# A change to a kernel

A Trainium2 kernel in raw Bass. Each change is traced through the code before it is run; then its result is given, and at the end why.

## The inputs

From the reference program:

~~~python
D_MODEL = 1024
BATCH = 1
SEQ = 256
DEPTH = 2
CHUNK = 64
N_A_LAYERS = DEPTH // 2
N_B_LAYERS = DEPTH - N_A_LAYERS
GMLP_BLOCK = 128
GMLP_WIDTH = D_MODEL
GMLP_GROUPS = 8
GMLP_GROUP_DIM = GMLP_WIDTH // GMLP_GROUPS
N_HEADS = 16
HEAD_DIM = D_MODEL // N_HEADS
LEFT_CHUNKS = 8
BAND = (LEFT_CHUNKS + 1) * CHUNK
PAD = LEFT_CHUNKS * CHUNK
REL_CLIP = 128
REL_SIZE = 2 * REL_CLIP + 1
D_FF = ((8 * D_MODEL // 3 + 127) // 128) * 128
CONV_WIDTH = 3
EPS = 1e-6
NEG_INF = -1e30
PLE_DIM = 256
SB_HEADS = 8
SB_HEAD_DIM = 64
SB_WIDTH = SB_HEADS * SB_HEAD_DIM
RW_HEADS = 8
RW_HEAD_DIM = 64
RW_WIDTH = RW_HEADS * RW_HEAD_DIM
RW_DECAY_LORA = 64
RW_AAA_LORA = 64
RW_GATE_LORA = 160
RW_GN_EPS = 64e-5
RW_IN = 3 * RW_WIDTH + RW_DECAY_LORA + RW_AAA_LORA + RW_GATE_LORA
HYB_IN = 3 * SB_WIDTH + RW_IN
HYB_OUT = SB_WIDTH + RW_WIDTH
MLA_HEADS = 16
MLA_NOPE = 64
MLA_ROPE = 32
MLA_V = 64
MLA_Q_RANK = 384
MLA_KV_RANK = 256
MLA_DOWN = MLA_Q_RANK + MLA_KV_RANK + MLA_ROPE
def setup_inputs(seed=0):
    out = dict(first_inputs(seed))
    for name, value in second_inputs(seed + 1).items():
        if name != "x":
            out[name + "_2"] = value
    return out
def setup_inputs(seed=0):
    import zlib
    import numpy as np
    out = dict(_drawn_inputs(seed))
    spreads = {}
    factors = {'a_v_norm_g': 5.007,
     'a_b_s': 7.592,
     'kv_norm_g': 8.0,
     'b_norm_g': 8.0,
     'f_conv_b': 5.26,
     'ffn_conv_b_2': 8.0,
     'ple_gate_norm_2': 5.866,
     'rw_a0_2': 4.227,
     'rw_k_k_2': 2.999,
     'rw_ln_w_2': 3.168,
     'rw_ln_b_2': 8.0,
     'mla_q_norm_2': 8.0,
     'mla_kv_norm_2': 5.198}
    for name, (base, spread) in spreads.items():
        noise = np.random.default_rng([zlib.crc32(name.encode()), seed]).standard_normal(out[name].shape)
        drawn = base * np.exp(spread * noise) if base else spread * noise
        out[name] = __import__('jax').numpy.asarray(drawn.astype(out[name].dtype))
    for name, factor in factors.items():
        out[name] = (out[name] * factor).astype(out[name].dtype)
    return out
~~~

## The kernel

This version passes the check below. Parts that the changes do not touch are left out, as marked.

~~~python
from contextlib import ExitStack
import numpy as np
import concourse.bass as bass
from concourse import mybir
F32 = mybir.dt.float32
F32R = mybir.dt.float32r
I32 = mybir.dt.int32
ALU = mybir.AluOpType
ACT = mybir.ActivationFunctionType
AX_X = mybir.AxisListType.X
P = 128
T = 256
D = 1024
KD = D // P
FF = 2816
KF = FF // P
# ... lines 17 to 22 left out
NEG = -1e30
HCON = 6 * 128 + 6 * 64
HEADS = 16
# ... lines 26 to 29 left out
MLA_SCALE = 96 ** -0.5
# ... lines 31 to 40 left out
_VECS = [("a_norm", 8), ("a_vnorm", 8), ("kv_norm", 8), ("b_norm", 8), ("f_norm0", 8), ("f_norm1", 8),
# ... lines 42 to 46 left out
         ("q_norm", 3), ("c_norm", 2), ("fin2", 8),
         ("eps", 1), ("gn_eps", 1), ("freq", 1), ("turn", 1), ("phase", 1), ("ln256", 1)]
VC, NV = {}, 0
for _name, _n in _VECS:
    VC[_name] = NV
# ... lines 52 to 58 stand in the diff
        def sem(name):
            return ctx.enter_context(nc.semaphore(name))
        def sb(name, shape, dt=F32, where=ctx):
            return where.enter_context(nc.sbuf_tensor(name, shape, dt))
        raw = [sb(f"raw{i}", [P, CHUNK]) for i in range(RING)]
        w_hi = [sb(f"w_hi{i}", [P, CHUNK], F32R) for i in range(RING)]
        w_lo = [sb(f"w_lo{i}", [P, CHUNK], F32R) for i in range(RING)]
# ... lines 66 to 73 stand in the diff
            xA = sb("xA", [P, KD, 2, T], F32R, ph)
# ... lines 75 to 86 left out
            with ExitStack() as f:
                at_qT = sb("at_qT", [P, KD, T], where=f)
# ... lines 89 to 118 stand in the diff
                w0b = sb("w0b", [P, 512], where=f)
# ... lines 120 to 138 left out
        ps = ctx.enter_context(nc.psum_tensor("ps", [P, 8, 512], F32))
        eye, ones = eye_ones[:, 0:P], eye_ones[:, P:2 * P]
        def half(bank, h):
            return ps[:, bank, T * h:T * h + T]
        def col(name, j=0, n=1):
            return vec[:, VC[name] + j:VC[name] + j + n]
# ... lines 145 to 160 left out
        sq_made = sem("sq_made")
# ... lines 162 to 167 stand in the diff
        dve_own = sem("dve_own")
# ... lines 169 to 175 left out
        down_bank = sem("down_bank")
# ... lines 177 to 183 stand in the diff
        hy_landed, lora_landed, sbk_zeroed = sem("hy_landed"), sem("lora_landed"), sem("sbk_zeroed")
# ... lines 185 to 195 left out
            sem(n) for n in ("ch_x", "ch_xs", "ch_u", "ch_us", "ch_s", "ch_st", "ch_y")]
# ... lines 197 to 207 stand in the diff
        block = ctx.enter_context(nc.Block())
# ... lines 209 to 217 left out
        class Own:
            def __init__(self, eng, s):
                self.eng, self.s, self.n = eng, s, 0
            def mark(self, ins):
                ins.then_inc(self.s, 1)
                self.n += 1
                return self.n
            def wait(self, n=None):
                self.eng.wait_ge(self.s, self.n if n is None else n)
# ... lines 227 to 245 left out
        def _(sp):
            for c in range(RING):
                sp.dma_start(raw[c][:], stream[c]).then_inc(raw_landed[c], 16)
            with sp.Fori(1, NCH // RING) as it:
                for s in range(RING):
                    sp.wait_ge(lo_made, it * RING + (s + 1 - RING))
                    src = stream[bass.ds(it * RING + s, 1)].rearrange("a p n -> p (a n)")
                    sp.dma_start(raw[s][:], src).then_inc(raw_landed[s], 16)
# ... lines 254 to 262 stand in the diff
            nc.gpsimd.memset(wsT[64:128, :, 0:64], 0.0).then_inc(gm_masked, 1)
            pool.wait_ge(h_updated, 8)
            nc.gpsimd.memset(at_k[64:128, 0:HEADS:2, :], 0.0).then_inc(k_zeroed, 1)
# ... lines 266 to 278 stand in the diff
            pool.wait_ge(h_updated, 32)
            pool.dma_start(ml_con[:], mlc).then_inc(ml_landed, 16)
            pool.dma_start(ml_pos[:], bass.AP(pos.tensor, 0, [[0, P], [1, T]])).then_inc(ml_landed, 16)
            pool.wait_ge(h_updated, 40)
            pool.dma_start(pl_in[:], p_t[1]).then_inc(p_landed, 16)
        @block.scalar
        def _(act):
            own = Own(act, act_own)
            def split_hi(c):
# ... lines 288 to 291 left out
                nc.scalar.activation(w_hi[c.slot][:], raw[c.slot][:], ACT.Copy).then_inc(hi_made, 1)
            def square_norm(n):
                for b in range(4):
# ... lines 295 to 298 left out
                    nc.scalar.activation(xt[:, 2 * b:2 * b + 2, :], hT[:, 2 * b:2 * b + 2, :],
# ... lines 300 to 312 stand in the diff
            def ffn(f):
                c0, base, both = C0[f"up{f}"], PAIRS * f, f < 2
                goff = KF if both else 0
                def linear(acc, bank, q, off):
                    for b in range(2):
                        j = 2 * q + b if isinstance(q, int) else q * 2 + b
                        last = nc.scalar.activation(acc[:, b, :], half(bank, b), ACT.Identity,
                                                    bias=dcol(f"cb{f}", j, off),
                                                    scale=dcol(f"cw{f}", j, off + 2 * (goff + KF)))
# ... lines 322 to 359 left out
            def attention(a, pr, pt, st):
                h0, m0 = HEADS * a, KD * a
# ... lines 362 to 370 stand in the diff
                    if h >= 2:
                        act.wait_ge(mixed, h0 + h - 1)
                    nc.scalar.activation(pt[h % 2][:], ps[:, 2 + h % 2, 0:384], ACT.Copy).then_inc(turned_copied, 1)
# ... lines 374 to 386 stand in the diff
            act.dma_start(wsT[:], wst).then_inc(gm_landed, 16)
            act.dma_start(bsb[:], bass.AP(bsp.tensor, 0, [[0, P], [P, KD], [1, P]])).then_inc(gm_landed, 16)
# ... lines 389 to 393 left out
            for g in range(8):
                split_hi(Chunk(g).ahead())
                act.wait_ge(chunk_used, g + 1)
                if g < 4:
                    dst = vnat[:, :, T * g:T * g + T]
                else:
                    dst = uT[:, 2 * (g - 4):2 * (g - 4) + 2, :]
                nc.scalar.activation(dst, ps[:, g % 4, :].rearrange("p (b t) -> p b t", b=2),
                                     ACT.Gelu_apprx_tanh).then_inc(gm_evac, 1)
                if g == 4:
                    act.wait_ge(gm_sums, 1)
                    nc.scalar.activation(gm_rs[:, 0:2], gm_rs[:, 2:4], ACT.Sqrt, bias=col("eps"),
                                         scale=1.0 / D).then_inc(gm_std, 1)
# ... lines 407 to 414 left out
            for g in range(12):
                split_hi(Chunk(C0["at_k"] + g).ahead())
                act.wait_ge(chunk_used, C0["at_k"] + g + 1)
                two = ps[:, g % 4, :].rearrange("p (b t) -> p b t", b=2)
                if g < 4:
                    if g == 0:
                        act.wait_ge(k_zeroed, 2)
                    nc.scalar.activation(at_k[0:64, 4 * g:4 * g + 4:2, :], two[0:64], ACT.Copy)
                    ins = nc.scalar.activation(at_k[64:128, 4 * g + 1:4 * g + 4:2, :], two[64:128], ACT.Copy)
# ... lines 424 to 430 stand in the diff
            square_norm(N_FF1)
# ... lines 432 to 455 left out
            for g in range(14):
                split_hi(Chunk(c0 + g).ahead())
                act.wait_ge(chunk_used, c0 + g + 1)
                two = ps[:, g % 3, :].rearrange("p (b t) -> p b t", b=2)
# ... lines 460 to 525 left out
            for b in range(2):
                act.wait_ge(y_var, b + 1)
                own.mark(nc.scalar.activation(slot[14][:, 2 * b:2 * b + 2, :],
                                              ps[:, b, :].rearrange("p (b t) -> p b t", b=2), ACT.Ln,
                                              bias=col("gn_eps")))
                own.wait()
                nc.scalar.activation(slot[14][:, 2 * b:2 * b + 2, :], slot[14][:, 2 * b:2 * b + 2, :], ACT.Exp,
                                     scale=-0.5).then_inc(y_rstd, 1)
# ... lines 534 to 541 left out
            def ple(i):
# ... lines 543 to 549 left out
                for b in range(4):
                    if b < 3:
                        act.wait_ge(e_done, 3 * i + b + 1)
                    else:
                        act.wait_ge(chunk_used, c0 + 1)
                    two = ps[:, b, :].rearrange("p (b t) -> p b t", b=2)
# ... lines 556 to 562 stand in the diff
# ... lines 563 to 565 left out
                    nc.scalar.activation(pl_sg[g % 2][:], ps[:, g, :].rearrange("p (b t) -> p b t", b=2),
                                         ACT.Sigmoid).then_inc(g_on, 1)
# ... lines 568 to 573 left out
            for g in range(3):
# ... lines 575 to 577 left out
                two = ps[:, g, 0:n * T].rearrange("p (b t) -> p b t", b=n)
                nc.scalar.activation(ml_c[:, 2 * g:2 * g + n, :], two, ACT.Copy)
                nc.scalar.activation(xt[:, 2 * g:2 * g + n, :], two, ACT.Square).then_inc(c_evac, 1)
# ... lines 581 to 587 stand in the diff
                nc.scalar.activation(xB[:, k, 0, :], xt[:, k, :], ACT.Copy).then_inc(c_hi, 1)
            act.wait_ge(fold_done, 1)
            src = ps[64:128, 6, 0:T].unsqueeze(1).broadcast_to([64, HEADS // 2, T])
            nc.scalar.activation(ml_k[64:128, 0:HEADS // 2, :], src, ACT.Copy).then_inc(kr_spread, 1)
            for g in range(20):
                if g in (0, 2, 5, 8, 12, 16):
                    split_hi(Chunk(C0["ml_q"] + (0, 2, 5, 8, 12, 16).index(g)).ahead())
# ... lines 595 to 601 stand in the diff
                    t, n = divmod(g - 16, 2)
                    ins = nc.scalar.activation(ml_v[:, t, 512 * n:512 * n + 512], ps[:, g % 4, :], ACT.Copy)
                ins.then_inc(ml_evac, 1)
            attention(1, ml_pr, ml_pt, ml_st)
# ... lines 606 to 612 left out
        def _(dve):
            own = Own(dve, dve_own)
            def link(ins):
                own.mark(ins)
                own.wait()
            def split_lo(c):
# ... lines 619 to 621 left out
                nc.vector.tensor_tensor(w_lo[c.slot][:], raw[c.slot][:], w_hi[c.slot][:].bitcast(F32),
                                        ALU.subtract).then_inc(lo_made, 1)
            def only_split(name, n):
                for j in range(n):
# ... lines 626 to 644 stand in the diff
                                        ALU.add).then_inc(h_updated, 1)
# ... lines 646 to 715 left out
            def attention(a, pr, st, bias):
# ... lines 717 to 750 stand in the diff
# ... lines 751 to 771 left out
            for k in range(KD):
# ... lines 773 to 775 left out
                xk = xt[:, k, :].rearrange("p (n i) -> p n i", n=2)
                link(nc.vector.scalar_tensor_tensor(
# ... lines 778 to 793 stand in the diff
            dve.wait_ge(bias_ready, 1)
            attention(0, at_pr, at_st, lambda h, t: at_bias[:, h, P:T] if t == 0 else at_bias[:, h, :])
# ... lines 796 to 798 left out
# ... lines 799 to 805 stand in the diff
            nc.vector.tensor_scalar(om_mu[:], col("rw_mu", 0, 15), -1.0, 1.0, ALU.mult, ALU.add).then_inc(mu_ready, 1)
            root(N_HY)
            dve.wait_ge(h_updated, 20)
            scale_x(OUT_HY, xA, "at_norm0")
# ... lines 810 to 835 left out
            for g in range(14):
# ... lines 837 to 843 left out
                for b in range(2 if g < 13 else 1):
                    dst = mixed_block(2 * j + b)
# ... lines 846 to 970 left out
            def ple(i):
                n, o = (N_PL0, OUT_PL0) if i == 0 else (N_PL1, OUT_PL1)
                c0 = C0[f"pl_p{i}"]
                dve.wait_ge(p_hi, i + 1)
                nc.vector.tensor_tensor(pl_x[:, :, 1, :], pl_in[:], pl_x[:, :, 0, :].bitcast(F32),
                                        ALU.subtract).then_inc(p_lo, 1)
                root(n)
# ... lines 978 to 987 stand in the diff
                    c = Chunk(c0 + 1 + g)
                    split_lo(c.ahead())
                    dve.wait_ge(g_on, 4 * i + g + 1)
                    link(nc.vector.tensor_tensor(pl_sg[g % 2][:], pl_sg[g % 2][:], pl_e[:, 2 * g:2 * g + 2, :], ALU.mult))
                    nc.vector.tensor_tensor(hT[:, 2 * g:2 * g + 2, :], hT[:, 2 * g:2 * g + 2, :], pl_sg[g % 2][:],
                                            ALU.add).then_inc(h_updated, 1)
# ... lines 994 to 1004 left out
            link(nc.vector.tensor_scalar(ml_n, ml_ang, 1.0 / two_pi, col("turn"), ALU.mult, ALU.add))
# ... lines 1006 to 1011 left out
            nc.vector.tensor_scalar(ml_ang, ml_ang, lim, -lim, ALU.min, ALU.max).then_inc(cs_arg, 1)
            for g in range(3):
                split_lo(Chunk(C0["ml_d"] + g).ahead())
            dve.wait_ge(c_evac, 3)
            dve.wait_ge(cs_made, 1)
# ... lines 1017 to 1026 stand in the diff
                    nc.vector.tensor_tensor(xB[:, k, 1, :], xt[:, k, :], xB[:, k, 0, :].bitcast(F32),
                                            ALU.subtract).then_inc(c_lo, 1)
            dve.wait_ge(fold_done, 2)
            src = ps[64:128, 7, 0:T].unsqueeze(1).broadcast_to([64, HEADS // 2, T])
            nc.vector.tensor_copy(ml_k[64:128, HEADS // 2:HEADS, :], src).then_inc(kr_spread, 1)
            for g in range(20):
                if g in (0, 2, 5, 8, 12, 16):
                    split_lo(Chunk(C0["ml_q"] + (0, 2, 5, 8, 12, 16).index(g)).ahead())
                if g < 8:
# ... lines 1036 to 1042 stand in the diff
            root(N_FF3)
            scale_x(OUT_FF3, xA, "ff_norm1")
            ffn(3)
# ... lines 1046 to 1052 stand in the diff
            def three(out, wh, wl, xh, xl, start, stop):
# ... lines 1054 to 1060 left out
            def plain(out, lhsT, rhs, start=True, stop=True):
                return nc.tensor.matmul(out, lhsT, rhs, start=start, stop=stop, skip_group_check=True)
            def weight(c, i, n=1):
                return w_hi[c.slot][:, P * i:P * (i + n)], w_lo[c.slot][:, P * i:P * (i + n)]
            def sum_squares(n):
# ... lines 1066 to 1078 stand in the diff
                last.then_inc(chunk_used, 1)
            def natural_chunk(c, bank, x, ready=None):
# ... lines 1081 to 1095 stand in the diff
                up_used = up_conv if both else prod_made
                def pair(q, par, cu, cg, ready=None, first=False):
                    if not first:
                        pe.wait_ge(up_used, q + (base - 1))
                    wide_chunk(cu, 2 * par, xA, ready)
# ... lines 1101 to 1131 left out
            def attention(a, q, k, v, pr, pt):
                h0, m0 = HEADS * a, KD * a
                def scores(h):
                    if h >= 2:
                        pe.wait_ge(max_made, h0 + h - 1)
                    plain(ps[:, h % 2, 0:P], q(h)[:, 0:P], k(h)[:, 0:P])
                    plain(ps[:, h % 2, P:384], q(h)[:, P:T], k(h)).then_inc(scored, 1)
                def turn(h):
                    pe.wait_ge(prob_made, h0 + h + 1)
# ... lines 1141 to 1147 stand in the diff
                    m, r = h // 2, 64 * (h % 2)
                    if m >= 4 and h % 2 == 0:
                        pe.wait_ge(o_lo, m0 + m - 3)
# ... lines 1151 to 1163 stand in the diff
            pe.wait_ge(vec_landed, 32)
# ... lines 1165 to 1172 left out
            for k in range(KD):
                for t in range(2):
# ... lines 1175 to 1180 stand in the diff
            for g in range(12):
                if g >= 4:
                    pe.wait_ge(qkv_evac, g - 3)
                x, o = (xB, OUT_KV) if g < 8 else (xA, OUT_Q)
# ... lines 1185 to 1193 left out
            def stick_scores(u):
                if u >= 2:
                    pe.wait_ge(arg_made, u - 1)
                for i in range(2):
                    h, bank = 2 * u + i, 4 + 2 * (u % 2) + i
# ... lines 1199 to 1201 left out
            def stick_after(u):
                pe.wait_ge(log_made, u + 1)
                for i in range(2):
                    bank = 4 + 2 * (u % 2) + i
# ... lines 1206 to 1350 left out
            def ple(i):
# ... lines 1352 to 1354 left out
                pe.wait_ge(p_lo, i + 1)
                pe.wait_ge(lo_made, c.count(1))
                for b in range(KD):
                    for k in range(2):
                        last = three(half(b // 2, b % 2), *weight(c, KD * k + b), pl_x[:, k, 0, :], pl_x[:, k, 1, :],
                                     k == 0, k == 1)
# ... lines 1361 to 1373 stand in the diff
                wide_chunk(Chunk(C0["ml_d"] + g), g, xA, x_ready(OUT_ML) if g == 0 else None)
# ... lines 1375 to 1385 stand in the diff
                for i in range(HEADS * kn):
# ... lines 1387 to 1439 left out
def _constants():
    i = np.arange(P)
    s = np.arange(64)
    eye, ones = np.eye(P), np.ones((P, P))
    after = (i[:, None] > i[None, :])
# ... lines 1445 to 1450 left out
    ot = (s[:, None] < s[None, :]) & ~dt
# ... lines 1452 to 1458 stand in the diff
def kernel(**inputs):
    import concourse.bacc as bacc
    from concourse.bass_utils import run_bass_kernel_spmd
    a = {k: np.asarray(v) for k, v in inputs.items()}
# ... lines 1463 to 1532 left out
~~~

## The check

Each version is built for the chip and then run in the instruction-level simulator with its race detector on. The run must end, and the outputs must be finite and agree with the reference within bounds. A version can fail by a data race, a semaphore race, a deadlock, NaN or inf, wrong values, a read of memory that it has not written, or a refusal by the build. The simulator fills memory that was never written with NaN and refuses most reads of bytes that still belong to an earlier tile.

## Change 1, to the kernel above

~~~diff
--- before.py
+++ after.py
@@ -52,7 +52,8 @@
     NV += _n
 OUT_GM, OUT_GATED, OUT_FF0, OUT_KV, OUT_Q, OUT_FF1, OUT_HY, OUT_FF2, OUT_PL0, OUT_ML, OUT_FF3, OUT_PL1 = range(12)
 N_GM, N_FF0, N_AT, N_FF1, N_FIN1, N_HY, N_FF2, N_PL0, N_ML, N_FF3, N_PL1, N_FIN2 = range(12)
-FINAL_XT = 8 * 13
+FINAL_XT = 8 * 12
+UNITS = ((0, 1), (1, 2), (2, 4), (4, 6), (6, 8))
 EVACS = {4: 2, 8: 2, 14: 2, 16: 2}
 def build(nc, stream, x_t, vecs, wst, bsp, rel, hyc, w0, lora, mlc, pos, p_t, out):
     with ExitStack() as ctx:
@@ -66,8 +67,9 @@
         hT = sb("hT", [P, KD, T])
         vec = sb("vec", [P, NV])
         eye_ones = sb("eye_ones", [P, 2 * P])
-        rs = sb("rs", [P, T])
-        std = sb("std", [P, T])
+        std = sb("std", [P, 2])
+        rs = sb("rs", [P, 2])
+        rs_diag = sb("rs_diag", [P, 2, P])
         xB = sb("xB", [P, KD, 2, T], F32R)
         with ExitStack() as ph:
             xt = sb("xt", [P, KD, T], where=ph)
@@ -89,30 +91,32 @@
                 at_k = sb("at_k", [P, HEADS, T], where=f)
                 at_v = sb("at_v", [P, 2, D], where=f)
                 at_bias = sb("at_bias", [P, HEADS, T], where=f)
-                at_pr = [sb(f"at_pr{i}", [P, 384], where=f) for i in range(2)]
+                at_pr = [sb(f"at_pr{i}", [P, 384], where=f) for i in range(3)]
                 at_pt = [sb(f"at_pt{i}", [P, 384], where=f) for i in range(2)]
-                at_st = sb("at_st", [P, 4, 2 * HEADS], where=f)
+                at_st = sb("at_st", [P, 3, 2 * HEADS], where=f)
             with ExitStack() as f:
                 ml_q = sb("ml_q", [P, HEADS, T], where=f)
                 ml_k = sb("ml_k", [P, HEADS, T], where=f)
                 ml_v = sb("ml_v", [P, 2, D], where=f)
                 ml_c = sb("ml_c", [P, 5, T], where=f)
-                ml_rs = sb("ml_rs", [P, 2, T], where=f)
-                ml_pr = [sb(f"ml_pr{i}", [P, 384], where=f) for i in range(2)]
+                ml_rs = sb("ml_rs", [P, 2, 4], where=f)
+                ml_pr = [sb(f"ml_pr{i}", [P, 384], where=f) for i in range(3)]
                 ml_pt = [sb(f"ml_pt{i}", [P, 384], where=f) for i in range(2)]
-                ml_st = sb("ml_st", [P, 4, 2 * HEADS], where=f)
+                ml_st = sb("ml_st", [P, 3, 2 * HEADS], where=f)
                 ml_con = sb("ml_con", [P, 384], where=f)
                 ml_cs = sb("ml_cs", [P, T], where=f)
                 ml_pos = sb("ml_pos", [P, T], I32, f)
                 ml_kr = sb("ml_kr", [P, T], where=f)
             ml_bias, ml_fold = ml_con[:, 0:256], ml_con[:, 256:384]
+            ml_diag = [t[:, 0:T].rearrange("p (a t) -> p a t", a=2) for t in ml_pt]
             ml_ang, ml_n = ml_pr[0][:, 0:T], ml_pr[1][:, 0:T]
             with ExitStack() as f:
                 pl_in = sb("pl_in", [P, 2, T], where=f)
                 pl_x = sb("pl_x", [P, 2, 2, T], F32R, f)
                 pl_e = sb("pl_e", [P, KD, T], where=f)
                 pl_sq = sb("pl_sq", [P, KD, T], where=f)
-                pl_rs = sb("pl_rs", [P, T], where=f)
+                pl_rs = sb("pl_rs", [P, 4], where=f)
+                pl_diag = sb("pl_diag", [P, 2, P], where=f)
                 pl_sg = [sb(f"pl_sg{i}", [P, 2, T], where=f) for i in range(2)]
             with ExitStack() as f:
                 hcon = sb("hcon", [P, HCON], where=f)
@@ -162,6 +166,7 @@
         ss_summed = sem("ss_summed")
         std_made = sem("std_made")
         rs_made = sem("rs_made")
+        rs_spread = sem("rs_spread")
         xt_made = sem("xt_made")
         x_hi_made = sem("x_hi_made")
         x_lo_made = sem("x_lo_made")
@@ -177,7 +182,7 @@
         gm_evac, gm_sums, gm_std, gm_scaled, gm_mixed, gm_masked = [
             sem(n) for n in ("gm_evac", "gm_sums", "gm_std", "gm_scaled", "gm_mixed", "gm_masked")]
         qkv_evac, k_zeroed, bias_ready = sem("qkv_evac"), sem("k_zeroed"), sem("bias_ready")
-        bias_landed = sem("bias_landed")
+        bias_landed, bias_negated = sem("bias_landed"), sem("bias_negated")
         scored, max_made, exp_made, prob_made, prob_turned, turned_copied, mixed = [
             sem(n) for n in ("scored", "max_made", "exp_made", "prob_made", "prob_turned", "turned_copied", "mixed")]
         o_hi, o_lo = sem("o_hi"), sem("o_lo")
@@ -197,11 +202,11 @@
         y_made, y_mean, yc_made, y_sq, y_var, y_rstd, g_proj, ro_made, ro_hi, ro_lo = [
             sem(n) for n in ("y_made", "y_mean", "yc_made", "y_sq", "y_var", "y_rstd", "g_proj", "ro_made", "ro_hi",
                              "ro_lo")]
-        p_landed, p_hi, p_lo, e_done, e_evac, e_sq, e_ss, e_std, e_made, g_on = [
-            sem(n) for n in ("p_landed", "p_hi", "p_lo", "e_done", "e_evac", "e_sq", "e_ss", "e_std", "e_made", "g_on")]
-        ml_landed, cs_arg, cs_made, c_evac, kr_made, c_sq, c_ss, c_std, c_made, c_hi, c_lo = [
-            sem(n) for n in ("ml_landed", "cs_arg", "cs_made", "c_evac", "kr_made", "c_sq", "c_ss", "c_std", "c_made",
-                             "c_hi", "c_lo")]
+        p_landed, p_hi, p_lo, e_done, e_evac, e_ss, e_std, e_rs, e_spread, g_on = [
+            sem(n) for n in ("p_landed", "p_hi", "p_lo", "e_done", "e_evac", "e_ss", "e_std", "e_rs", "e_spread", "g_on")]
+        ml_landed, cs_arg, cs_made, c_evac, kr_made, c_ss, c_std, c_rs, c_spread, c_made, c_hi, c_lo = [
+            sem(n) for n in ("ml_landed", "cs_arg", "cs_made", "c_evac", "kr_made", "c_ss", "c_std", "c_rs", "c_spread",
+                             "c_made", "c_hi", "c_lo")]
         up_done, ml_evac, ml_rope, fold_done, kr_spread = [
             sem(n) for n in ("up_done", "ml_evac", "ml_rope", "fold_done", "kr_spread")]
         stored = sem("stored")
@@ -254,9 +259,10 @@
             for c in range(NCH // RING * RING, NCH):
                 sp.wait_ge(lo_made, c + 1 - RING)
                 sp.dma_start(raw[c % RING][:], stream[c]).then_inc(raw_landed[c % RING], 16)
-            sp.wait_ge(xt_made, FINAL_XT)
-            sp.dma_start(out, xt[:]).then_inc(stored, 16)
-            sp.wait_ge(stored, 16)
+            for b in range(4):
+                sp.wait_ge(xt_made, FINAL_XT + 2 * b + 2)
+                sp.dma_start(out[:, 2 * b:2 * b + 2], xt[:, 2 * b:2 * b + 2]).then_inc(stored, 16)
+            sp.wait_ge(stored, 64)
         @block.gpsimd
         def _(pool):
             pool.wait_ge(gm_landed, 32)
@@ -266,13 +272,16 @@
             nc.gpsimd.memset(at_k[0:64, 1:HEADS:2, :], 0.0).then_inc(k_zeroed, 1)
             pool.dma_start(at_bias[:], rel).then_inc(bias_landed, 16)
             pool.wait_ge(bias_landed, 16)
-            nc.gpsimd.memset(at_bias[0:64, :, 192:256], NEG).then_inc(bias_ready, 1)
+            pool.wait_ge(k_zeroed, 2)
+            nc.gpsimd.tensor_scalar(at_bias[:], at_bias[:], -1.0, None, ALU.mult).then_inc(bias_negated, 1)
+            pool.wait_ge(bias_negated, 1)
+            nc.gpsimd.memset(at_bias[0:64, :, 192:256], -NEG).then_inc(bias_ready, 1)
             pool.wait_ge(h_updated, 16)
             pool.dma_start(hcon[:], hyc[:, 2 * P:]).then_inc(hy_landed, 16)
             pool.dma_start(w0b[:], bass.AP(w0.tensor, 0, [[0, P], [1, 512]])).then_inc(hy_landed, 16)
             nc.gpsimd.memset(sb_k[64:128, 0:SB_HEADS:2, :], 0.0).then_inc(sbk_zeroed, 1)
             nc.gpsimd.memset(sb_k[0:64, 1:SB_HEADS:2, :], 0.0).then_inc(sbk_zeroed, 1)
-            pool.wait_ge(x_lo_made, 4 * (OUT_HY + 1))
+            pool.wait_ge(x_lo_made, 5 * (OUT_HY + 1))
             pool.dma_start(lora_w[:], lora).then_inc(lora_landed, 16)
             pool.wait_ge(h_updated, 28)
             pool.dma_start(pl_in[:], p_t[0]).then_inc(p_landed, 16)
@@ -300,13 +309,12 @@
                                          ACT.Square).then_inc(sq_made, 1)
                 nc.scalar.preload_act_table(ACT.Sqrt)
                 act.wait_ge(ss_summed, n + 1)
-                nc.scalar.activation(std[:], half(4, 0), ACT.Sqrt, bias=col("eps"),
+                nc.scalar.activation(std[:], ps[:, 4, 0:2], ACT.Sqrt, bias=col("eps"),
                                      scale=1.0 / D).then_inc(std_made, 1)
             def round_x(o, dst):
-                for b in range(4):
-                    act.wait_ge(xt_made, 8 * o + 2 * b + 2)
-                    nc.scalar.activation(dst[:, 2 * b:2 * b + 2, 0, :], xt[:, 2 * b:2 * b + 2, :],
-                                         ACT.Copy).then_inc(x_hi_made, 1)
+                for lo, hi in UNITS:
+                    act.wait_ge(xt_made, 8 * o + hi)
+                    nc.scalar.activation(dst[:, lo:hi, 0, :], xt[:, lo:hi, :], ACT.Copy).then_inc(x_hi_made, 1)
             def only_split(name, n, start=0):
                 for j in range(start, n):
                     split_hi(Chunk(C0[name] + j).ahead())
@@ -362,9 +370,9 @@
                 def exponent(h):
                     act.wait_ge(max_made, h0 + h + 1)
                     for t, (lo, hi) in enumerate(((0, P), (P, 384))):
-                        last = nc.scalar.activation(pr[h % 2][:, lo:hi], pr[h % 2][:, lo:hi], ACT.Exp,
-                                                    bias=st[:, 1, 2 * h + t:2 * h + t + 1],
-                                                    accum_out=st[:, 2, 2 * h + t:2 * h + t + 1])
+                        last = nc.scalar.activation(pr[h % 3][:, lo:hi], pr[h % 3][:, lo:hi], ACT.Exp, scale=-1.0,
+                                                    bias=st[:, 0, 2 * h + t:2 * h + t + 1],
+                                                    accum_out=st[:, 1, 2 * h + t:2 * h + t + 1])
                     last.then_inc(exp_made, 1)
                 def copy_turned(h):
                     act.wait_ge(prob_turned, h0 + h + 1)
@@ -374,13 +382,13 @@
                 def round_o(m):
                     act.wait_ge(mixed, h0 + 2 * m + 2)
                     nc.scalar.activation(xB[:, m, 0, :], half(4 + m % 4, 0), ACT.Copy).then_inc(o_hi, 1)
-                for i in range(HEADS + 3):
+                for i in range(HEADS + 4):
                     if i < HEADS:
                         exponent(i)
-                    if 1 <= i <= HEADS:
-                        copy_turned(i - 1)
-                    if i >= 4 and i % 2 == 0:
-                        round_o(i // 2 - 2)
+                    if 2 <= i <= HEADS + 1:
+                        copy_turned(i - 2)
+                    if i >= 5 and i % 2:
+                        round_o((i - 5) // 2)
             act.dma_start(hT[:], x_t).then_inc(x_landed, 16)
             act.dma_start(vec[:], vecs).then_inc(vec_landed, 16)
             act.dma_start(eye_ones[:], hyc[:, 0:2 * P]).then_inc(vec_landed, 16)
@@ -424,7 +432,7 @@
                 elif g < 8:
                     ins = nc.scalar.activation(at_v[:, :, T * (g - 4):T * (g - 3)], two, ACT.Copy)
                 else:
-                    ins = nc.scalar.activation(at_qT[:, 2 * (g - 8):2 * (g - 8) + 2, :], two, ACT.Copy, scale=0.125)
+                    ins = nc.scalar.activation(at_qT[:, 2 * (g - 8):2 * (g - 8) + 2, :], two, ACT.Copy, scale=-0.125)
                 ins.then_inc(qkv_evac, 1)
             attention(0, at_pr, at_pt, at_st)
             only_split("at_o", 4)
@@ -556,7 +564,8 @@
                     nc.scalar.activation(pl_e[:, 2 * b:2 * b + 2, :], two, ACT.Copy)
                     nc.scalar.activation(pl_sq[:, 2 * b:2 * b + 2, :], two, ACT.Square).then_inc(e_evac, 1)
                 act.wait_ge(e_ss, i + 1)
-                nc.scalar.activation(pl_rs[:], half(5, 0), ACT.Sqrt, bias=col("eps"), scale=1.0 / D).then_inc(e_std, 1)
+                nc.scalar.activation(pl_rs[:, 0:2], ps[:, 6, 0:2], ACT.Sqrt, bias=col("eps"),
+                                     scale=1.0 / D).then_inc(e_std, 1)
                 for g in range(4):
                     c = Chunk(c0 + 1 + g)
                     split_hi(c.ahead())
@@ -581,7 +590,7 @@
             nc.scalar.preload_act_table(ACT.Sqrt)
             for j, width in enumerate((384, 256)):
                 act.wait_ge(c_ss, j + 1)
-                nc.scalar.activation(ml_rs[:, j, :], half(4 + j, 0), ACT.Sqrt, bias=col("eps"),
+                nc.scalar.activation(ml_rs[:, j, 0:2], ps[:, 4 + j, 0:2], ACT.Sqrt, bias=col("eps"),
                                      scale=1.0 / width).then_inc(c_std, 1)
             for k in range(5):
                 act.wait_ge(c_made, k + 1)
@@ -595,7 +604,7 @@
                 wait_up(act, g)
                 two = ps[:, g % 4, :].rearrange("p (b t) -> p b t", b=2)
                 if g < 8:
-                    ins = nc.scalar.activation(ml_q[0:64, 2 * g:2 * g + 2, :], two[0:64], ACT.Copy, scale=MLA_SCALE)
+                    ins = nc.scalar.activation(ml_q[0:64, 2 * g:2 * g + 2, :], two[0:64], ACT.Copy, scale=-MLA_SCALE)
                 elif g < 16:
                     ins = nc.scalar.activation(ml_k[0:64, 2 * (g - 8):2 * (g - 8) + 2, :], two[0:64], ACT.Copy)
                 else:
@@ -626,19 +635,24 @@
                     split_lo(Chunk(C0[name] + j).ahead())
             def root(n):
                 dve.wait_ge(std_made, n + 1)
-                nc.vector.reciprocal(rs[:], std[:]).then_inc(rs_made, 1)
-                dve.wait_ge(rs_made, n + 1)
-            def rest_x(o, dst, b):
-                dve.wait_ge(x_hi_made, 4 * o + b + 1)
-                nc.vector.tensor_tensor(dst[:, 2 * b:2 * b + 2, 1, :], xt[:, 2 * b:2 * b + 2, :],
-                                        dst[:, 2 * b:2 * b + 2, 0, :].bitcast(F32), ALU.subtract).then_inc(x_lo_made, 1)
+                link(nc.vector.reciprocal(rs[:], std[:]))
+                for t in range(2):
+                    last = nc.vector.tensor_scalar(rs_diag[:, t, :], eye, rs[:, t:t + 1], None, ALU.mult)
+                last.then_inc(rs_made, 1)
+                dve.wait_ge(rs_spread, n + 1)
+            def rest_x(o, dst, u):
+                lo, hi = UNITS[u]
+                dve.wait_ge(x_hi_made, 5 * o + u + 1)
+                nc.vector.tensor_tensor(dst[:, lo:hi, 1, :], xt[:, lo:hi, :], dst[:, lo:hi, 0, :].bitcast(F32),
+                                        ALU.subtract).then_inc(x_lo_made, 1)
+            rest_after = {2: 0, 3: 1, 5: 2, 7: 3}
             def scale_x(o, dst, gain):
                 for k in range(KD):
-                    nc.vector.scalar_tensor_tensor(out=xt[:, k, :], in0=hT[:, k, :], scalar=col(gain, k), in1=rs[:],
+                    nc.vector.scalar_tensor_tensor(out=xt[:, k, :], in0=hT[:, k, :], scalar=col(gain, k), in1=half(5, 0),
                                                    op0=ALU.mult, op1=ALU.mult).then_inc(xt_made, 1)
-                    if k >= 3 and k % 2:
-                        rest_x(o, dst, (k - 3) // 2)
-                rest_x(o, dst, 3)
+                    if k in rest_after:
+                        rest_x(o, dst, rest_after[k])
+                rest_x(o, dst, 4)
             def add_quarter(b, bank):
                 nc.vector.tensor_tensor(hT[:, 2 * b:2 * b + 2, :], hT[:, 2 * b:2 * b + 2, :],
                                         ps[:, bank, :].rearrange("p (b t) -> p b t", b=2),
@@ -717,34 +731,31 @@
                 h0, m0 = HEADS * a, KD * a
                 def biased_max(h):
                     dve.wait_ge(scored, h0 + h + 1)
-                    if h >= 2:
-                        dve.wait_ge(prob_turned, h0 + h - 1)
+                    if h >= 3:
+                        dve.wait_ge(prob_turned, h0 + h - 2)
                     for t, (lo, hi) in enumerate(((0, P), (P, 384))):
-                        own.mark(nc.vector.tensor_tensor_reduce(
-                            pr[h % 2][:, lo:hi], ps[:, h % 2, lo:hi], bias(h, t), 1.0, -3e38, ALU.add, ALU.max,
-                            st[:, 0, 2 * h + t:2 * h + t + 1]))
-                    own.wait()
-                    nc.vector.tensor_scalar(st[:, 1, 2 * h:2 * h + 2], st[:, 0, 2 * h:2 * h + 2], -1.0, None,
-                                            ALU.mult).then_inc(max_made, 1)
+                        last = nc.vector.tensor_tensor_reduce(
+                            pr[h % 3][:, lo:hi], ps[:, h % 2, lo:hi], bias(h, t), 1.0, 3e38, ALU.add, ALU.min,
+                            st[:, 0, 2 * h + t:2 * h + t + 1])
+                    last.then_inc(max_made, 1)
                 def normalise(h):
                     dve.wait_ge(exp_made, h0 + h + 1)
-                    link(nc.vector.reciprocal(st[:, 3, 2 * h:2 * h + 2], st[:, 2, 2 * h:2 * h + 2]))
+                    link(nc.vector.reciprocal(st[:, 2, 2 * h:2 * h + 2], st[:, 1, 2 * h:2 * h + 2]))
                     for t, (lo, hi) in enumerate(((0, P), (P, 384))):
-                        last = nc.vector.tensor_scalar(pr[h % 2][:, lo:hi], pr[h % 2][:, lo:hi],
-                                                       st[:, 3, 2 * h + t:2 * h + t + 1], None, ALU.mult)
+                        last = nc.vector.tensor_scalar(pr[h % 3][:, lo:hi], pr[h % 3][:, lo:hi],
+                                                       st[:, 2, 2 * h + t:2 * h + t + 1], None, ALU.mult)
                     last.then_inc(prob_made, 1)
                 def rest_o(m):
                     dve.wait_ge(o_hi, m0 + m + 1)
                     nc.vector.tensor_tensor(xB[:, m, 1, :], half(4 + m % 4, 0), xB[:, m, 0, :].bitcast(F32),
                                             ALU.subtract).then_inc(o_lo, 1)
-                for i in range(HEADS + 3):
+                for i in range(HEADS + 5):
                     if i < HEADS:
                         biased_max(i)
                     if 1 <= i <= HEADS:
                         normalise(i - 1)
-                    if i >= 5 and i % 2:
-                        rest_o((i - 5) // 2)
-                rest_o(KD - 1)
+                    if i >= 6 and i % 2 == 0:
+                        rest_o((i - 6) // 2)
             dve.wait_ge(vec_landed, 32)
             for c in range(AHEAD):
                 split_lo(Chunk(c))
@@ -778,16 +789,16 @@
                     out=xk, in0=half(4 + k // 2, k % 2).rearrange("p (n i) -> p n i", n=2), scalar=col("a_vnorm", k),
                     in1=bsb[:, k:k + 1, :].broadcast_to([P, 2, P]), op0=ALU.mult, op1=ALU.add))
                 nc.vector.tensor_tensor(xt[:, k, :], xt[:, k, :], uT[:, k, :], ALU.mult).then_inc(xt_made, 1)
-                if k >= 3 and k % 2:
-                    rest_x(OUT_GATED, xB, (k - 3) // 2)
-            rest_x(OUT_GATED, xB, 3)
+                if k in rest_after:
+                    rest_x(OUT_GATED, xB, rest_after[k])
+            rest_x(OUT_GATED, xB, 4)
             add_projection("gm_o")
             root(N_FF0)
             scale_x(OUT_FF0, xA, "f_norm0")
             ffn(0)
             root(N_AT)
             scale_x(OUT_KV, xB, "kv_norm")
-            dve.wait_ge(x_lo_made, 4 * OUT_Q)
+            dve.wait_ge(x_lo_made, 5 * OUT_Q)
             scale_x(OUT_Q, xA, "b_norm")
             for g in range(12):
                 split_lo(Chunk(C0["at_k"] + g).ahead())
@@ -799,7 +810,7 @@
             ffn(1)
             root(N_FIN1)
             for k in range(KD):
-                ins = nc.vector.scalar_tensor_tensor(out=hT[:, k, :], in0=hT[:, k, :], scalar=col("fin1", k), in1=rs[:],
+                ins = nc.vector.scalar_tensor_tensor(out=hT[:, k, :], in0=hT[:, k, :], scalar=col("fin1", k), in1=half(5, 0),
                                                      op0=ALU.mult, op1=ALU.mult)
                 if k % 2:
                     ins.then_inc(h_updated, 1)
@@ -978,10 +989,14 @@
                 scale_x(o, xA, f"pl_gnorm{i}")
                 split_lo(Chunk(c0).ahead())
                 dve.wait_ge(e_std, i + 1)
-                link(nc.vector.reciprocal(pl_rs[:], pl_rs[:]))
+                link(nc.vector.reciprocal(pl_rs[:, 2:4], pl_rs[:, 0:2]))
+                for t in range(2):
+                    last = nc.vector.tensor_scalar(pl_diag[:, t, :], eye, pl_rs[:, 2 + t:3 + t], None, ALU.mult)
+                last.then_inc(e_rs, 1)
+                dve.wait_ge(e_spread, i + 1)
                 for k in range(KD):
                     own.mark(nc.vector.scalar_tensor_tensor(out=pl_e[:, k, :], in0=pl_e[:, k, :],
-                                                            scalar=col(f"pl_norm{i}", k), in1=pl_rs[:], op0=ALU.mult,
+                                                            scalar=col(f"pl_norm{i}", k), in1=half(7, 0), op0=ALU.mult,
                                                             op1=ALU.mult))
                 own.wait()
                 for g in range(4):
@@ -1017,10 +1032,15 @@
             nc.vector.tensor_tensor(ml_kr[64:128, :], half(2, 1)[64:128], ml_cs[64:128, :], ALU.mult).then_inc(kr_made, 1)
             for j in range(2):
                 dve.wait_ge(c_std, j + 1)
-                link(nc.vector.reciprocal(ml_rs[:, j, :], ml_rs[:, j, :]))
+                link(nc.vector.reciprocal(ml_rs[:, j, 2:4], ml_rs[:, j, 0:2]))
+                for t in range(2):
+                    last = nc.vector.tensor_scalar(ml_diag[j][:, t, :], eye, ml_rs[:, j, 2 + t:3 + t], None, ALU.mult)
+                last.then_inc(c_rs, 1)
+            for j in range(2):
+                dve.wait_ge(c_spread, j + 1)
                 for k in ((0, 1, 2), (3, 4))[j]:
                     gain = col("q_norm", k) if j == 0 else col("c_norm", k - 3)
-                    nc.vector.scalar_tensor_tensor(out=xt[:, k, :], in0=ml_c[:, k, :], scalar=gain, in1=ml_rs[:, j, :],
+                    nc.vector.scalar_tensor_tensor(out=xt[:, k, :], in0=ml_c[:, k, :], scalar=gain, in1=half(4 + j, 0),
                                                    op0=ALU.mult, op1=ALU.mult).then_inc(c_made, 1)
                 for k in ((0, 1, 2), (3, 4))[j]:
                     dve.wait_ge(c_hi, k + 1)
@@ -1036,7 +1056,7 @@
                     wait_up(dve, g)
                     nc.vector.scalar_tensor_tensor(
                         out=ml_q[64:128, 2 * g:2 * g + 2, :], in0=ps[64:128, g % 4, :].rearrange("p (b t) -> p b t", b=2),
-                        scalar=MLA_SCALE, in1=ml_cs[64:128, :].unsqueeze(1).broadcast_to([64, 2, T]), op0=ALU.mult,
+                        scalar=-MLA_SCALE, in1=ml_cs[64:128, :].unsqueeze(1).broadcast_to([64, 2, T]), op0=ALU.mult,
                         op1=ALU.mult).then_inc(ml_rope, 1)
             attention(1, ml_pr, ml_st, lambda h, t: ml_bias[:, P:T] if t == 0 else ml_bias[:, 0:T])
             add_projection("ml_o")
@@ -1046,7 +1066,7 @@
             ple(1)
             root(N_FIN2)
             for k in range(KD):
-                nc.vector.scalar_tensor_tensor(out=xt[:, k, :], in0=hT[:, k, :], scalar=col("fin2", k), in1=rs[:],
+                nc.vector.scalar_tensor_tensor(out=xt[:, k, :], in0=hT[:, k, :], scalar=col("fin2", k), in1=half(5, 0),
                                                op0=ALU.mult, op1=ALU.mult).then_inc(xt_made, 1)
         @block.tensor
         def _(pe):
@@ -1066,13 +1086,25 @@
                 for b in range(4):
                     pe.wait_ge(sq_made, 4 * n + b + 1)
                     for k in (2 * b, 2 * b + 1):
-                        last = plain(half(4, 0), ones, xt[:, k, :], start=k == 0, stop=k == KD - 1)
+                        for t in range(2):
+                            last = plain(ps[:, 4, t:t + 1], xt[:, k, P * t:P * t + P], ones[:, 0:1], k == 0 and t == 0,
+                                         k == KD - 1)
                 last.then_inc(ss_summed, 1)
+                pe.wait_ge(rs_made, n + 1)
+                plain(half(5, 0), ones, rs_diag[:].rearrange("p a t -> p (a t)")).then_inc(rs_spread, 1)
             def wide_chunk(c, bank, x, ready=None):
                 pe.wait_ge(lo_made, c.count(1))
                 for k in range(KD):
                     if ready is not None:
-                        ready(k)
+                        ready(k, x_hi_made)
+                        for part in range(2):
+                            for b in range(2):
+                                plain(half(bank, b), weight(c, 2 * k + b)[part], x[:, k, 0, :],
+                                      k == 0 and b == 0 and part == 0, False)
+                        ready(k, x_lo_made)
+                        for b in range(2):
+                            last = plain(half(bank, b), weight(c, 2 * k + b)[0], x[:, k, 1, :], False, k == KD - 1)
+                        continue
                     for b in range(2):
                         last = three(half(bank, b), *weight(c, 2 * k + b), x[:, k, 0, :], x[:, k, 1, :],
                                      k == 0 and b == 0, k == KD - 1)
@@ -1081,15 +1113,16 @@
                 pe.wait_ge(lo_made, c.count(1))
                 for k in range(KD):
                     if ready is not None:
-                        ready(k)
+                        ready(k, x_lo_made)
                     for t in range(2):
                         last = three_natural(half(bank, t), x[:, k, 0, P * t:P * t + P], x[:, k, 1, P * t:P * t + P],
                                              *weight(c, 2 * k, 2), k == 0 and t == 0, k == KD - 1)
                 last.then_inc(chunk_used, 1)
             def x_ready(o):
-                def ready(k):
-                    if k % 2 == 0:
-                        pe.wait_ge(x_lo_made, 4 * o + k // 2 + 1)
+                def ready(k, made):
+                    for u, (lo, _) in enumerate(UNITS):
+                        if lo == k:
+                            pe.wait_ge(made, 5 * o + u + 1)
                 return ready
             def ffn(f, n, o):
                 c0, base, both = C0[f"up{f}"], PAIRS * f, f < 2
@@ -1141,7 +1174,7 @@
                     if h >= 2:
                         pe.wait_ge(turned_copied, h0 + h - 1)
                     for i in range(3):
-                        last = nc.tensor.transpose(ps[:, 2 + h % 2, P * i:P * i + P], pr[h % 2][:, P * i:P * i + P], eye)
+                        last = nc.tensor.transpose(ps[:, 2 + h % 2, P * i:P * i + P], pr[h % 3][:, P * i:P * i + P], eye)
                     last.then_inc(prob_turned, 1)
                 def mix(h):
                     pe.wait_ge(turned_copied, h0 + h + 1)
@@ -1151,13 +1184,13 @@
                     out = half(4 + m % 4, 0)[r:r + 64]
                     plain(out, v[:, 0, 64 * h:64 * h + 64], pt[h % 2][:, 0:T], stop=False)
                     plain(out[:, P:T], v[:, 1, 64 * h:64 * h + 64], pt[h % 2][:, T:384], start=False).then_inc(mixed, 1)
-                for i in range(HEADS + 2):
+                for i in range(HEADS + 3):
                     if i < HEADS:
                         scores(i)
-                    if 1 <= i <= HEADS:
-                        turn(i - 1)
-                    if i >= 2:
-                        mix(i - 2)
+                    if 2 <= i <= HEADS + 1:
+                        turn(i - 2)
+                    if i >= 3:
+                        mix(i - 3)
             def project(name, x, ready):
                 for g in range(4):
                     wide_chunk(Chunk(C0[name] + g), 4 + g, x, ready if g == 0 else None)
@@ -1175,6 +1208,7 @@
                     last = plain(half(4 + k // 2, k % 2)[:, P * t:P * t + P], vnat[:, t, P * k:P * k + P], wsT[:, k, :])
                 if k % 2:
                     last.then_inc(gm_mixed, 1)
+            pe.wait_ge(xt_made, 8 * OUT_GATED + 2)
             project("gm_o", xB, x_ready(OUT_GATED))
             ffn(0, N_FF0, OUT_FF0)
             sum_squares(N_AT)
@@ -1361,13 +1395,19 @@
                     if b % 2 and b < KD - 1:
                         last.then_inc(e_done, 1)
                 last.then_inc(chunk_used, 1)
-                for b in range(4):
-                    pe.wait_ge(e_evac, 4 * i + b + 1)
-                    for k in (2 * b, 2 * b + 1):
-                        last = plain(half(5, 0), ones, pl_sq[:, k, :], k == 0, k == KD - 1)
-                last.then_inc(e_ss, 1)
                 for g in range(4):
+                    pe.wait_ge(e_evac, 4 * i + g + 1)
                     wide_chunk(Chunk(C0[f"pl_g{i}"] + g), g, xA, x_ready(o) if g == 0 else None)
+                    if g == 0:
+                        pe.wait_ge(e_evac, 4 * i + 4)
+                        for k in range(KD):
+                            for t in range(2):
+                                last = plain(ps[:, 6, t:t + 1], pl_sq[:, k, P * t:P * t + P], ones[:, 0:1],
+                                             k == 0 and t == 0, k == KD - 1)
+                        last.then_inc(e_ss, 1)
+                    elif g == 1:
+                        pe.wait_ge(e_rs, i + 1)
+                        plain(half(7, 0), ones, pl_diag[:].rearrange("p a t -> p (a t)")).then_inc(e_spread, 1)
             ple(0)
             sum_squares(N_ML)
             for g in range(3):
@@ -1375,11 +1415,16 @@
             for j, ks in enumerate(((0, 1, 2), (3, 4))):
                 for k in ks:
                     pe.wait_ge(c_evac, k // 2 + 1)
-                    last = plain(half(4 + j, 0), ones, xt[:, k, :], k == ks[0], k == ks[-1])
+                    for t in range(2):
+                        last = plain(ps[:, 4 + j, t:t + 1], xt[:, k, P * t:P * t + P], ones[:, 0:1],
+                                     k == ks[0] and t == 0, k == ks[-1])
                 last.then_inc(c_ss, 1)
             pe.wait_ge(kr_made, 1)
             for bank in (6, 7):
                 plain(ps[:, bank, 0:T], ml_fold[64:128, :], ml_kr[64:128, :]).then_inc(fold_done, 1)
+            for j in range(2):
+                pe.wait_ge(c_rs, j + 1)
+                plain(half(4 + j, 0), ones, ml_pt[j][:, 0:T]).then_inc(c_spread, 1)
             group = 0
             pe.wait_ge(c_evac, 3)
             for kn, name, k0 in ((3, "ml_q", 0), (2, "ml_k", 3)):
@@ -1452,7 +1497,7 @@
     strict, incl = s[:, None] < s[None, :], s[:, None] <= s[None, :]
     small = [np.concatenate([m, m], 0) for m in (d, dt, ot, strict, incl, np.eye(64))]
     hyc = np.concatenate([eye, ones, after, tri, head, head / 64.0, cum, cum_x] + small, 1)
-    causal = np.where(i[None, :] <= i[:, None], 0.0, NEG)
+    causal = np.where(i[None, :] <= i[:, None], 0.0, -NEG)
     fold = (i[:, None] >= 64) & (i[:, None] % 32 == i[None, :] % 32)
     mlc = np.concatenate([np.zeros((P, P)), causal, fold], 1)
     return np.ascontiguousarray(hyc, np.float32), np.ascontiguousarray(mlc, np.float32)
~~~

### Trace

1. The hunks in order.
- Constants: `FINAL_XT` goes from 104 to 96, and `UNITS` has five spans.
- SBUF: `std`, `rs` become [P,2]; `rs_diag` is new; `at_pr`/`ml_pr` get three buffers; `at_st`/`ml_st` get three rows; `ml_rs`, `pl_rs` shrink; `pl_diag` and `ml_diag` (a view of `ml_pt`) are new.
- Semaphores: `rs_spread`, `bias_negated`, `e_rs`, `e_spread`, `c_rs`, `c_spread` are added; `e_sq`, `e_made`, `c_sq` go.
- SP: output stored in four parts.
- Pool: bias negated; the `x_lo_made` count uses 5.
- ACT: Sqrt of two columns, `round_x` over units, negated exponent, later `copy_turned`/`round_o`.
- DVE: diagonal of `rs`, gains read `half(5, 0)`, min-reduce, later `rest_o`.
- PE: column sums, spread matmul, `wide_chunk` split in hi and lo parts, later turn and mix, `ple` and `ml` spreads.
- Constants: causal mask sign.

2. `FINAL_XT`. Increments of `xt_made` come from each `scale_x` (8), from the gated block (8) and from the last loop (8). The OUT_ indices run 0 to 11, each starting at 8 * o, so 12 sets precede the last loop: 96. The old wait was 104, the total after the last loop. The new waits are 98, 100, 102, 104, pairs of blocks written in order on one engine. `stored` ends at 4 × 16 = 64, and the only wait is for 64. This closes.

3. `sum_squares`: output `ps[:, 4, t:t + 1]`, stationary `xt[:, k, P*t:P*t+P]` (128 × 128), moving `ones[:, 0:1]`; the result is [128 tokens, 1]. Flags: start only at k = 0, t = 0. Does the t = 1 group start on stale data? The start clears the bits of the whole bank over four quadrants, so t = 1 at k = 0 finds its bit clear and overwrites, as the Trainium skill's PSUM page says. Both columns accumulate after that. ACT reads `ps[:, 4, 0:2]` after `ss_summed`. Correct.

4. Spread. `rs_diag[:, t, :]` = eye × rs column; `ones.T @ rs_diag` gives rs[t] on every partition, free size 256. `link` makes the reciprocal land before its use as a scalar. The second tensor_scalar's increment covers the first, on an in-order engine. PE waits `rs_made` n+1, and writes bank 5 half 0. DVE waits `rs_spread` n+1 before reading. Is bank 5 free when PE writes it? Its preceding users are DVE reads, mostly add_quarter reads of banks 4 to 7: `sq_made` needs updated hT, and rs_made follows on DVE after those reads. The bank is then free.

5. Who writes bank 5 while `scale_x` reads it? After the spread, PE starts the next wide chunks. In `ffn`, `pair` uses banks 2 * par and others of unprinted choice; `down` banks 4 to 7 come after products, which DVE makes after `scale_x`. For `at_k`, banks g % 4. For `gm` input, banks g % 4; for `ml_d`, banks 0 to 2. The reads are then earlier than bank 4 to 7 use: `half(4 + j)` in ML follows `c_evac`, which follows xA. N_AT is used for two `scale_x` calls, OUT_KV and OUT_Q; PE between them does `at_k` chunks to banks 0 to 3, and attention's `mix` into bank 4 on comes after q evacuations. `project` never immediately follows a `root`. In hybrid, the banks are in left-out lines (`ps[:, g % 3, :]` for the 14 chunks); later bank 5 use needs data after xA.

6. N_FIN1: DVE reads half(5,0) into hT, then `root(N_HY)`. PE's next sum, into bank 4, waits `sq_made` from squares of the new hT. The bank 5 write waits `rs_made`, after the reads on DVE. Closed. For N_FIN2 nothing follows.

7. SBUF reuse of `rs`, `std`, `rs_diag`. ACT's next `std` write follows `ss_summed` n+1, behind the earlier reciprocal through the h_updated/sq chain. `rs_diag` is rewritten by DVE after `rs_spread` of the previous n. `link` covers DVE's own order.

8. UNITS: spans 0-1, 1-2, 2-4, 4-6, 6-8. `round_x` waits 8*o+hi: 1, 2, 4, 6, 8. `rest_after` {2:0, 3:1, 5:2, 7:3}, then unit 4. At k = 2, three blocks made, unit 0 needs 1; k = 3 unit 1 needs 2; k = 5 unit 2 needs 4; k = 7 unit 3 needs 6. No cycle. Five increments per set, and waits use 5 * o + u + 1. The final counts agree: Pool waits 5 * (OUT_HY + 1), DVE 5 * OUT_Q. Any other `4 *` use would be in unseen lines.

9. `wide_chunk` with `ready`: hi part first, `weight(...)[part]` against x hi, then w_hi against x lo. Start only on the first matmul of the bank; `True` at k = 0, b = 0, part = 0. b = 1's half finds bits clear. The stop falls on the lo part. `ready` at k without a unit start (3, 5, 7) does no wait. The early PE entry is the new hazard: with `x_hi_made` rather than `x_lo_made`, PE may write bank 4 before DVE's work is done. In `project("gm_o", …)` bank 4 holds the gm_mixed blocks k = 0, 1, read by DVE; the new `pe.wait_ge(xt_made, 8 * OUT_GATED + 2)` covers both. Later groups need banks 5 to 7, after the whole of group 0, which waits for lo of unit 4: all reads past.

10. The o projections: `ready` there comes from a left-out form. If it is not None, it must now accept (k, made). Its call lines are left out, so nothing printed contradicts it.

11. Attention arithmetic. q is scaled by −0.125 (or −MLA_SCALE, both rope and nope parts), bias is negated and masks become +1e30, so `pr` = −(s+b). Min from 3e38 gives −max, and `Exp` with scale −1 and that bias gives exp(s+b−max). On Pool, the negation waits for the DMA, and the +1e30 memset waits `bias_negated`. Rows of `st`: 0 min, 1 sum, 2 reciprocal; three rows suffice.

12. Attention slots. `biased_max(3)` waits `prob_turned` 1 (h0 = 0): head 0's last reader of `pr[0]` has finished; at h = 15 the wait is 13, covering head 12. `scores(h)` in bank h % 2 waits for max h−2. `turn(h)` waits `prob_made` h+1 and `turned_copied` h−1. DVE at i issues max(i), then normalise(i−1); max(i) needs turn(i−3), which PE issues in trip i−1, before scores(i). No cycle. Last trips: PE i = 18 gives mix(15); ACT i = 17 copies 15 and i = 19 gives round_o(7); DVE i = 20 gives rest_o(7). `mix(8)` at PE i = 11 waits `o_lo` 1, made at DVE i = 6 after ACT i = 5. Closed.

13. `ple`. Group g waits `e_evac` 4i+g+1, so bank g is free. Sums go to bank 6, the spread to bank 7, apart from DVE's bank 5. Does a cycle arise through splitting? `e_spread` comes after group 1, chunk c0+2, while DVE before that wait has split only as far as `Chunk(c0).ahead()`. That needs an `AHEAD` of at least 2; the value is left out, so the point stays open, though a ring with a prefetch depth of one would be unusual.

14. ML. `ml_diag[j]` is in `ml_pt[j]`, read by PE after `c_rs`, and first overwritten by `copy_turned` much later on data behind it. ACT reads bank 4 or 5 before `c_std`, and each spread follows `c_rs`. DVE publishes `kr_made` before waiting `c_std`, and PE takes them in that order. `ml_pr[0]` and `[1]` remain the angle scratch, untouched by the diagonals.

15. Operands and space. Every `scalar_tensor_tensor` has at most one PSUM input, as the skill's PSUM page demands. Pool touches SBUF only. `rs`/`std` save about 1 KiB net of `rs_diag`; attention adds 1.5 KiB less the `st` row, so growth is below half a KiB.

16. No fault is found in the printed lines. The riskiest new access is PE's early write of bank 4 in `project("gm_o")`, closed by `pe.wait_ge(xt_made, 8 * OUT_GATED + 2)`; the remaining doubt is the split depth in step 13, where failure would be a deadlock. The forecast is a pass.

Verdict before the run: it passes the check (chance of passing: 80 in 100).

### Result

The version passed the check.

## Why change 1 passed

A near version failed with a data race:

~~~text
PsumBankConflict: PSUM bank conflict (core 0): PE WRITE(ps) and the earlier DVE READ(ps) both use PSUM bank 4, partitions 0-31, and nothing orders them: the earlier instruction is DVE instruction #50 and engine PE is only synchronized with DVE instructions through #49.
[cut]
~~~

From that version to this one:

~~~diff
--- before.py
+++ after.py
@@ -273,4 +273,5 @@
             pool.dma_start(at_bias[:], rel).then_inc(bias_landed, 16)
             pool.wait_ge(bias_landed, 16)
+            pool.wait_ge(k_zeroed, 2)
             nc.gpsimd.tensor_scalar(at_bias[:], at_bias[:], -1.0, None, ALU.mult).then_inc(bias_negated, 1)
             pool.wait_ge(bias_negated, 1)
@@ -1208,4 +1209,5 @@
                 if k % 2:
                     last.then_inc(gm_mixed, 1)
+            pe.wait_ge(xt_made, 8 * OUT_GATED + 2)
             project("gm_o", xB, x_ready(OUT_GATED))
             ffn(0, N_FF0, OUT_FF0)
~~~

The easiest place to break is bank 4 at `project("gm_o", xB, x_ready(OUT_GATED))`. It holds gated blocks k = 0 and 1 in `half(4 + k // 2, k % 2)`, which DVE reads, and group 0 of the projection writes the same bank. `OUT_GATED` is 1. The split `wide_chunk` first waits only for `x_hi_made` 5 × 1 + 0 + 1 = 6. ACT gives that after `xt_made` 8 × 1 + 1 = 9, when block 0 alone is done. The old wait was for `x_lo_made` 5, which DVE raised after k = 3, past both reads.

`pe.wait_ge(xt_made, 8 * OUT_GATED + 2)` waits for 10, so both reads have ended. Groups 1 to 3 use banks 5 to 7 after group 0 has waited for the lo part of the last unit.

The near version lacks that line. Its message has PE writing bank 4 against DVE read #50, with PE synchronized through #49. Likely #49 is the multiply that raises `xt_made` to 9, and #50 block 1's `scalar_tensor_tensor`. The rule, no two engines unordered on one PSUM bank, comes from the message. The Trainium skill's PSUM page states it per bank and quadrant, whichever columns are touched. On a chip: not run.

The trace in hindsight. The forecast was right. Step 9 named PE's earlier entry through `x_hi_made`, bank 4, blocks 0 and 1, and the line that covers both; the near run shows that same conflict. Step 13 left open whether `AHEAD` reaches 2, since `e_spread` follows the group that uses chunk c0 + 2; the pass settles that no deadlock arises in the simulator. Step 10 rested on the left-out calls that pass `ready`, and step 5 on unprinted bank use in the ffn and hybrid parts; the pass shows no fault there.

To carry over. When a matmul's wait moves from a late product of an engine to an earlier one, check which PSUM reads of that engine the old wait also covered, and count what the new wait covers in the bank about to be written.
